# A change to a kernel

A Trainium2 kernel in raw Bass. Each change is traced through the code before it is run; then its result is given, and at the end why.

## The inputs

From the reference program:

~~~python
D_MODEL = 1024
BATCH = 1
SEQ = 2048
DEPTH = 2
GRID_W = 64
CTX_LEN = 256
D_MIX = 1024
FOUR_GROUPS = 4
FOUR_DIM = 64
D_FOUR = FOUR_GROUPS * FOUR_DIM
NA_HEADS = 6
NA_HEAD_DIM = 64
D_NA = NA_HEADS * NA_HEAD_DIM
NA_KH = 8
NA_KW = 16
GLA_HEADS = 4
GLA_DK = 48
GLA_DV = 96
D_GLA_K = GLA_HEADS * GLA_DK
D_GLA_V = GLA_HEADS * GLA_DV
GLA_RANK = 16
GLA_TAU = 16.0
GLA_CHUNK = 64
ROPE_BASE = 10000.0
EPS = 1e-6
IN_SIZES = (D_FOUR, D_FOUR, D_NA, D_NA, D_NA, D_NA, D_GLA_K, D_GLA_K, D_GLA_V, D_GLA_V, GLA_RANK, GLA_RANK)
D_IN = sum(IN_SIZES)
IN_SPLITS = tuple(int(s) for s in np.cumsum(IN_SIZES)[:-1])
_first_inputs = first_inputs
_narrow_inputs = first_inputs
DEPTH_2 = 1
N_HEADS = 8
HEAD_DIM = 64
ATTN_WIDTH = N_HEADS * HEAD_DIM
DILATIONS = ((128, 1), (512, 4), (2048, 16))
BLK = 128
ROPE_THETA = 10000.0
GMLP_GROUPS = 4
GMLP_WIDTH = D_MODEL // 2
GMLP_GROUP_DIM = GMLP_WIDTH // GMLP_GROUPS
CHUNK = 128
IN_COLS = 4 * ATTN_WIDTH + 3 * GMLP_WIDTH
def setup_inputs(seed=0):
    out = dict(first_inputs(seed))
    for name, value in second_inputs(seed + 1).items():
        if name != "x":
            out[name + "_2"] = value
    return out
def setup_inputs(seed=0):
    import zlib
    import numpy as np
    out = dict(_drawn_inputs(seed))
    spreads = {}
    factors = {'ctx': 3.016,
     'q_norm_2': 8.0,
     'k_norm_2': 8.0,
     'ln_v_g_2': 5.587,
     'ln_v_b_2': 6.109,
     'b_spatial_2': 2.918,
     'g_ple_2': 2.861,
     'b_ple_gate_2': 2.991}
    for name, (base, spread) in spreads.items():
        noise = np.random.default_rng([zlib.crc32(name.encode()), seed]).standard_normal(out[name].shape)
        drawn = base * np.exp(spread * noise) if base else spread * noise
        out[name] = __import__('jax').numpy.asarray(drawn.astype(out[name].dtype))
    for name, factor in factors.items():
        out[name] = (out[name] * factor).astype(out[name].dtype)
    return out
~~~

## The kernel

This version passes the check below. Parts that the changes do not touch are left out, as marked.

~~~python
import math
import numpy as np
import concourse.bass as bass
from concourse import mybir
from contextlib import contextmanager
F32 = mybir.dt.float32
F32R = mybir.dt.float32r
I32 = mybir.dt.int32
ALU = mybir.AluOpType
ACT = mybir.ActivationFunctionType
AX = mybir.AxisListType
D = 1024
# ... lines 13 to 19 left out
D_FOUR, D_NA, D_GK, D_GV = 256, 384, 192, 384
NA_H, NA_D = 6, 64
# ... lines 22 to 27 left out
TM = 1024 + D_NA + D_GV
# ... lines 29 to 35 left out
class Phase:
    def __init__(self, nc, name):
        self.nc, self.name = nc, name
    def sb(self, name, shape, dt=F32):
        return self.nc.alloc_sbuf_tensor(f"{self.name}_{name}", list(shape), dt)
    def ps(self, name, shape=(128, 512)):
        return self.nc.alloc_psum_tensor(f"{self.name}_{name}", list(shape), F32)
    def sem(self, name):
        return self.nc.alloc_semaphore(f"{self.name}_{name}")
# ... lines 45 to 60 left out
def ada_phase(nc, l, io, keep):
    with phase(nc, "ada") as P:
# ... lines 63 to 67 left out
        acc = [P.ps(f"acc{n}") for n in range(6)]
        tp = P.ps("tp")
# ... lines 70 to 73 left out
        with nc.Block() as block:
# ... lines 75 to 90 left out
            def _(pe):
# ... lines 92 to 99 left out
                for j in range(2 * KC):
                    last = nc.tensor.transpose(tp[:, 2 * j:2 * j + 2], arow[:, j * 128:(j + 1) * 128],
                                               keep["ident"][0:2, 0:2])
# ... lines 103 to 116 left out
def norm_transpose(P, nc, src, hT, ident, eps, groups, scale_of, shift_of, pre=None, copied=None):
# ... lines 118 to 124 left out
    tp = [P.ps(f"ntp{b}") for b in range(4)]
# ... lines 126 to 136 left out
    with nc.Block() as block:
        @block.sync
        def _(sp):
# ... lines 140 to 143 left out
            for g, n in enumerate(groups):
# ... lines 145 to 164 left out
        def act_evac(act, g):
            n = groups[g]
            for k in range(1, KC, 2):
# ... lines 168 to 172 left out
                act.activation(hT.hi[:, k, 512 * g:512 * g + 128 * n], tm[k % 4][:, 0:128 * n], ACT.Copy).then_inc(hi_ok[1], 1)
        @block.scalar
        def _(act):
            for g, n in enumerate(groups):
# ... lines 177 to 230 left out
        def _(pe):
            for g, n in enumerate(groups):
                pe.wait_ge(xn_ok, g + 1)
                for k in range(KC):
# ... lines 235 to 237 left out
                    for t in range(n):
                        last = nc.tensor.transpose(tp[k % 4][:, t * 128:(t + 1) * 128],
                                                   xb[g % 3][:, t, k * 128:(k + 1) * 128], ident[:, :])
                    last.then_inc(tp_ok, 1)
                nc.tensor.drain().then_inc(x_free, 1)
def project_cm(P, nc, hT, w, dst, n_chunks):
# ... lines 244 to 247 left out
    acc = [P.ps(f"acc{b}") for b in range(len(TT))]
# ... lines 249 to 259 left out
    with nc.Block() as block:
# ... lines 261 to 281 left out
        def _(pe):
            pe.drain().then_inc(mm_ok, 2 * len(TT))
            def body(i, j):
                c = 2 * i + j
                pe.wait_ge(w_ok, c + 2)
                for n, (t0, tn) in enumerate(TT):
# ... lines 288 to 294 left out
        def _(dve):
# ... lines 296 to 304 left out
            def body(i, j):
# ... lines 306 to 309 left out
                for n, (t0, tn) in enumerate(TT):
# ... lines 311 to 315 left out
        def _(act):
            act.drain().then_inc(ev_act, nA)
            def body(i, j):
                c = 2 * i + j
                act.wait_ge(z_out[j], 16 * i + 1)
                for n, (t0, tn) in enumerate(TT):
                    if n % 2:
                        act.wait_ge(mm_ok, len(TT) * (c + 2) + n + 1)
                        act.activation(zo[j][:, t0:t0 + tn], acc[n][:, 0:tn], ACT.Copy).then_inc(ev_act, 1)
            both(act, body)
def project_tm(P, nc, hT, w, dst, widths, funcs, tiles, heads=None):
# ... lines 327 to 330 left out
    acc = [P.ps(f"tacc{b}") for b in range(3)]
# ... lines 332 to 334 left out
    units = {n: u for u, n in enumerate(c * tiles + t for c in range(n_chunks) if funcs[c] is None for t in range(tiles))}
    mm_ok, ev = [P.sem(s) for s in ("tmm_ok", "tev")]
    with nc.Block() as block:
        @block.sync
        def _(sp):
# ... lines 340 to 347 left out
            for c in range(n_chunks):
                if c + 1 < n_chunks:
                    load(c + 1)
                for t in range(tiles):
                    n = c * tiles + t
                    if n in units:
                        heads.finished(sp, units[n])
# ... lines 355 to 375 left out
        def _(dve):
# ... lines 377 to 389 left out
            for c in range(n_chunks):
                for t in range(tiles):
# ... lines 392 to 394 left out
                    if n in units:
                        heads.dve(dve, units[n], acc[n % 3], zo[n % 3], ev, z_out[n % 3], 16 * (n // 3))
        @block.gpsimd
        def _(pool):
# ... lines 399 to 404 left out
            for c in range(n_chunks):
                for t in range(tiles):
# ... lines 407 to 409 left out
                    if n in units:
                        heads.pool(pool, units[n], zo[n % 3], z_out[n % 3], 16 * (n // 3))
        @block.scalar
        def _(act):
            if heads:
                heads.tables_act(act)
            for c in range(n_chunks):
                for t in range(tiles):
                    n = c * tiles + t
                    act.wait_ge(mm_ok, n + 1)
                    if n in units:
                        heads.act(act, units[n], acc[n % 3])
# ... lines 422 to 425 left out
class Neighbourhood:
    def __init__(self, P):
        self.q = P.sb("q", [128, 3, LT])
        self.kk = P.sb("k", [128, 3, LT])
        self.t2 = P.sb("t2", [128, NA_H, 15, GRID])
        self.ti = P.sb("ti", [128, NA_H, 9 * GRID + LC])
# ... lines 432 to 435 left out
    def load(self, eng, l, io):
# ... lines 437 to 442 left out
        for s in range(2):
            for h in range(NA_H):
# ... lines 445 to 458 left out
    def bias(self, nc, dve):
# ... lines 460 to 463 left out
        nc.vector.tensor_tensor(t2[:, :, :, :].rearrange("p h r c -> p (h r) c"), t2[:, :, :, :].rearrange("p h r c -> p (h r) c"),
                                self.cmask[:, None, :].to_broadcast([128, NA_H * 15, GRID]), ALU.add)
# ... lines 466 to 471 left out
def fourier_phase(nc, l, io, keep, na):
    with phase(nc, "four") as P:
# ... lines 474 to 483 left out
        acc = [P.ps(f"acc{b}") for b in range(6)]
        fx_in, w_in, d1_in, d2_in, w2_mm, w2_ok, ab_mm, ab_dve, ab_act, y_mm, y_ev, o_mm, o_ev = [P.sem(s) for s in (
            "fx_in", "w_in", "d1_in", "d2_in", "w2_mm", "w2_ok", "ab_mm", "ab_dve", "ab_act", "y_mm", "y_ev",
            "o_mm", "o_ev")]
# ... lines 488 to 493 left out
        with nc.Block() as block:
# ... lines 495 to 513 left out
            def _(pool):
                na.clear(nc, pool)
                na.scale(nc, pool)
                for n in range(NO):
                    pool.wait_ge(o_ev, n + 1)
                    if n < 16:
                        dst = io["mix"][0:LX, 0:256].rearrange("(a b c) d -> b a c d", a=16, b=16)[n, :, :, :]
                        pool.dma_start(dst, fo[n % 3][:, :]).then_inc(o_out[n % 3], 16)
                    else:
                        pool.dma_start(io["mix"][LX + (n - 16) * 128:LX + (n - 15) * 128, 0:256],
                                       fo[n % 3][:, :]).then_inc(o_out[n % 3], 16)
                for j in range(3):
                    pool.wait_ge(o_out[j], 16 * (NO // 3))
            @block.tensor
            def _(pe):
                pe.wait_ge(w_in, 32)
                for m in range(2):
                    for cs in range(2):
                        for k in range(2):
                            last = nc.tensor.matmul(acc[m][:, cs * 256:(cs + 1) * 256], dch[:, cs, k, m * 128:(m + 1) * 128],
                                                    wf[:, k, :], start=(k == 0), stop=(k == 1))
                last.then_inc(w2_mm, 1)
                pe.wait_ge(w2_ok, 1)
                pe.wait_ge(fx_in, 16)
                for t in range(NAB):
                    if t >= 2:
                        pe.wait_ge(ab_act if t % 2 else ab_dve, t // 2)
                    for k in range(2):
                        lhs = fx[:, k, t:LX:N2] if t < N2 else fx[:, k, LX + (t - N2) * 128:LX + (t - N2 + 1) * 128]
                        last = nc.tensor.matmul(acc[2 + t % 2][:, :], lhs, w2[:, k, :], start=(k == 0), stop=(k == 1))
                    last.then_inc(ab_mm, 1)
                pe.wait_ge(d1_in, 16)
                pe.wait_ge(ab_dve, NAB // 2)
                pe.wait_ge(ab_act, NAB // 2)
                for t in range(N2):
                    if t >= 2:
                        pe.wait_ge(y_ev, t - 1)
                    b = acc[4 + t % 2]
                    nc.tensor.matmul(b[:, 0:256], d1[:, t, 0, :], ab[:, t, 0:256], start=True, stop=False)
                    nc.tensor.matmul(b[:, 0:256], d1[:, t, 2, :], ab[:, t, 256:512], start=False, stop=True)
                    nc.tensor.matmul(b[:, 256:512], d1[:, t, 1, :], ab[:, t, 0:256], start=True, stop=False)
                    nc.tensor.matmul(b[:, 256:512], d1[:, t, 0, :], ab[:, t, 256:512], start=False, stop=True).then_inc(y_mm, 1)
                pe.wait_ge(d2_in, 32)
                for n in range(NO):
                    if n >= 2:
                        pe.wait_ge(o_ev, n - 1)
                    b = acc[n % 2]
                    if n < 16:
                        pe.wait_ge(yi_in[n // 4], 16)
                        nc.tensor.matmul(b[:, 0:256], d2[:, 0, :], ab[:, n, 0:256], start=True, stop=False)
                        last = nc.tensor.matmul(b[:, 0:256], d2[:, 1, :], ab[:, n, 256:512], start=False, stop=True)
                    else:
                        for k in range(2):
                            for cs in range(2):
                                last = nc.tensor.matmul(b[:, 0:256], dc[:, cs, k, (n - 16) * 128:(n - 15) * 128],
                                                        ab[:, N2 + k, cs * 256:(cs + 1) * 256],
                                                        start=(k + cs == 0), stop=(k + cs == 2))
                    last.then_inc(o_mm, 1)
            @block.vector
            def _(dve):
                dve.wait_ge(w2_mm, 1)
                nc.vector.tensor_copy(w2[:, 0, :], acc[0][:, :])
                nc.vector.tensor_copy(w2[:, 1, :], acc[1][:, :]).then_inc(w2_ok, 1)
                for t in range(0, NAB, 2):
                    dve.wait_ge(ab_mm, t + 1)
                    nc.vector.tensor_copy(ab[:, t, :], acc[2][:, :]).then_inc(ab_dve, 1)
                na.bias(nc, dve)
                for n in range(NO):
                    dve.wait_ge(o_mm, n + 1)
                    if n >= 3:
                        dve.wait_ge(o_out[n % 3], 16 * (n // 3))
                    nc.vector.tensor_copy(fo[n % 3][:, :], acc[n % 2][:, 0:256]).then_inc(o_ev, 1)
            @block.scalar
            def _(act):
                for t in range(1, NAB, 2):
                    act.wait_ge(ab_mm, t + 1)
                    act.activation(ab[:, t, :], acc[3][:, :], ACT.Copy).then_inc(ab_act, 1)
                for t in range(N2):
                    act.wait_ge(y_mm, t + 1)
                    if t >= 4:
                        act.wait_ge(y_out[t % 4], 16 * (t // 4))
                    act.activation(yo[t % 4][:, :], acc[4 + t % 2][:, :], ACT.Copy).then_inc(y_ev, 1)
def neighbourhood_phase(nc, l, io, keep, na):
    with phase(nc, "na") as P:
# ... lines 598 to 612 stand in the diff
            w0 = min(max(2 * i - 4, 0), ROWS - KH)
            inner = 2 <= i < ROWS // 2 - 2
            tiles.append((128 * i, w0, 9 if inner else 8, w0 - 2 * i + 7, inner))
        for i in range(LC // 128):
# ... lines 617 to 622 stand in the diff
            out = [(0, j, 128, j * 128, w0 // 2 + j) for j in range(wl // 128)]
            out += [(1, j, 128, wl + j * 128, NX + j) for j in range(2)]
            if wl % 128:
                out.append((1, 2, 64, wl - 64, w0 // 2 + wl // 128))
            return out
        with nc.Block() as block:
            @block.sync
            def _(sp):
                sp.dma_start(v[:, :, :], io["ztm"][:, 1024:1024 + D_NA].rearrange("(t p) c -> p t c", p=128)).then_inc(v_in, 16)
                for i, t in enumerate(tiles):
                    sp.wait_ge(o_ev, i + 1)
                    sp.dma_start(io["mix"][t[0]:t[0] + 128, 256:640], o[i % 2][:, :]).then_inc(o_out[i % 2], 16)
                for j in range(2):
                    sp.wait_ge(o_out[j], 16 * (len(tiles) // 2))
            @block.tensor
            def _(pe):
                def score_pair(p):
                    i, c = units[2 * p][0], units[2 * p][1] // 2
                    tok, w0, nr, _, _ = tiles[i]
                    if p >= 1:
                        pe.wait_ge(m_ok, 2 * p)
                    wl = nr * GRID
                    spans = [(a, min(a + 512, wl), w0 * GRID + a) for a in range(0, wl, 512)] + [(wl, wl + 256, LX)]
                    for a, b, k0 in spans:
                        for h in range(2):
                            last = nc.tensor.matmul(sp_ps[h][:, a:b], q[64 * h:64 * h + 64, c, tok:tok + 128],
                                                    kk[64 * h:64 * h + 64, c, k0:k0 + b - a], start=True, stop=True)
                    last.then_inc(s_mm, 1)
                def transposes(n):
                    i, h = units[n]
                    pe.wait_ge(e_ok, n + 1)
                    ks = key_tiles(i)
                    if n >= 1:
                        pe.wait_ge(ta_ev, n)
                    local = [x for x in ks if x[0] == 0]
                    for _, j, nk, c0, _ in local:
                        last = nc.tensor.transpose(tpa[0:nk, j * 128:(j + 1) * 128], s_sb[n % 3][:, c0:c0 + nk], keep["ident"][:, :])
                    (last if local else pe.drain()).then_inc(ta_mm, 1)
                    if n >= 1:
                        pe.wait_ge(tb_ev, n)
                    for bk, j, nk, c0, _ in ks:
# ... lines 664 to 691 stand in the diff
                    i, h = units[n]
                    _, _, nr, b0, inner = tiles[i]
                    wl = nr * GRID
                    dve.wait_ge(s_mm, n // 2 + 1)
                    if n >= 3:
                        dve.wait_ge(tb_mm, n - 2)
                    ps, ss, m = sp_ps[h % 2], s_sb[n % 3], st[:, i % 2, h, :]
                    if inner:
                        nc.vector.tensor_tensor_reduce(out=ss[:, 0:wl + 256], in0=ps[:, 0:wl + 256], in1=ti[:, h, :], scale=-1.0,
                                                       scalar=HIGHEST, op0=ALU.add, op1=ALU.min, accum_out=m[:, 1:2]).then_inc(m_ok, 1)
                        return
                    if nr:
                        bias = t2[:, h, b0:b0 + nr, :].rearrange("p r c -> p (r c)")
                        nc.vector.tensor_tensor_reduce(out=ss[:, 0:wl], in0=ps[:, 0:wl], in1=bias, scale=-1.0, scalar=HIGHEST,
                                                       op0=ALU.add, op1=ALU.min, accum_out=m[:, 0:1])
                        dve.drain()
                    nc.vector.tensor_scalar(ss[:, wl:wl + 256], ps[:, wl:wl + 256], -1.0, m[:, 0:1] if nr else HIGHEST,
                                            ALU.mult, ALU.min, accum_out=m[:, 1:2]).then_inc(m_ok, 1)
# ... lines 710 to 740 stand in the diff
                    i, h = units[n]
                    w = tiles[i][2] * GRID + 256
                    act.wait_ge(m_ok, n + 1)
                    if h == 0 and i >= 2:
                        act.wait_ge(o_ev, i - 1)
# ... lines 746 to 763 stand in the diff
    order = [fwd, list(range(NCH - 1, LX // CH - 1, -1)) + list(range(LX // CH - 1, -1, -1))]
    TT = [(i * 512, min(512, LT - i * 512)) for i in range((LT + 511) // 512)]
    with phase(nc, "gla") as P:
        perm = P.sb("perm", [128, 128])
        mask = P.sb("mask", [128, 2, 128], I32)
        start = P.sb("start", [128, LT])
        wa = P.sb("wa", [64, 256])
        ba = P.sb("ba", [128, 4])
        z = P.sb("z", [64, LT])
        q = P.sb("q", [128, LT])
        k = P.sb("k", [128, LT])
        v = P.sb("v", [128, NT, 2 * GDV])
        b = [P.sb(f"b{d}", [128, LT]) for d in range(2)]
        t1 = [P.sb(f"t{d}", [128, LT]) for d in range(2)]
        cs, sn = t1[0][:, 0:LX], t1[1][:, 0:LX]
        qd = [P.sb(f"qd{d}", [128, LT]) for d in range(2)]
        kd = [P.sb(f"kd{d}", [128, LT]) for d in range(2)]
        kt = [P.sb(f"kt{d}", [128, NT, 128]) for d in range(2)]
        eb = P.sb("eb", [128, 2, NCH])
        S = P.sb("S", [128, 2, NCH, GDV])
        at = P.sb("at", [128, 2, 2, 128])
        asum = [P.sb(f"asum{j}", [128, 2, 128]) for j in range(2)]
        o = [P.sb(f"o{j}", [128, 2 * GDV]) for j in range(2)]
        bank = [P.ps(f"bank{n}") for n in range(8)]
        turn = lambda d, n: bank[(5 * d + n) % 8]
        ups = [[bank[2 * p + j] for j in range(2)] for p in range(2)]
        aps = [[bank[2 * j + h] for h in range(2)] for j in range(2)]
        ops = [[bank[4 + 2 * j + h] for h in range(2)] for j in range(2)]
        UB = 5
        batches = [range(s0, min(s0 + UB, NCH - 1)) for s0 in range(0, NCH - 1, UB)]
        NB = len(batches)
        names = ("perm_in", "cst_in", "q_in", "k_in", "v_in", "rot_mm", "rot_ev", "qk_ok", "g_mm", "abs_ok", "min_ok", "ln_ok", "b_ok",
                 "exp_q", "exp_k", "end_ok", "exp_e", "qd_ok", "kd_ok", "kte_ok", "kt_mm", "kt_dve", "kt_act", "u_mm", "s_ok",
                 "a_mm", "a_ok", "o_mm", "o_ok")
        m = {n: P.sem(n) for n in names}
        o_out = [P.sem(f"o_out{j}") for j in range(2)]
        KG = (NT + 3) // 4
        KD, KA = (KG + 1) // 2, KG // 2
        def group(g):
            return range(4 * g, min(4 * g + 4, NT))
        def store(sp, g):
            hh, n = g // NT, g % NT
            sp.wait_ge(m["o_ok"], g + 1)
            sp.dma_start(io["mix"][n * 128:(n + 1) * 128, 640 + hh * 192:640 + (hh + 1) * 192],
                         o[g % 2][:, :]).then_inc(o_out[g % 2], 16)
        with nc.Block() as block:
            @block.sync
            def _(sp):
                def load_qk(hh):
                    sp.dma_start(q[:, :], io["zcm"][8 + hh, :, :]).then_inc(m["q_in"], 16)
                    sp.dma_start(cs, io["rope_cs"][:, 0, :]).then_inc(m["k_in"], 16)
                    sp.dma_start(sn, io["rope_cs"][:, 1, :]).then_inc(m["k_in"], 16)
                    sp.dma_start(k[:, :], io["zcm"][10 + hh, :, :]).then_inc(m["k_in"], 16)
                sp.dma_start(perm[:, :], io["rope_perm"]).then_inc(m["perm_in"], 16)
                load_qk(0)
                for dst, src in ((mask[:, :, :], io["gla_mask"]), (start[:, :], io["chunk_start"]),
                                 (wa[:, :], io["w_alpha"][bass.ds(l, 1), :, :].rearrange("a p n -> p (a n)")),
                                 (ba[:, :], io["b_alpha"][bass.ds(l, 1), :, :].rearrange("a p n -> p (a n)")),
                                 (z[0:RANK, :], io["zcm"][8, GDK:64, :]), (z[32:32 + RANK, :], io["zcm"][8, 64 + GDK:128, :])):
                    sp.dma_start(dst, src).then_inc(m["cst_in"], 16)
                for hh in range(2):
                    if hh:
                        sp.wait_ge(m["kt_mm"], 2 * KG)
                        sp.wait_ge(m["kd_ok"], 2)
                        sp.wait_ge(m["qd_ok"], 2)
                        load_qk(1)
                        for n in range(NT):
                            store(sp, n)
                    c0 = 1024 + D_NA + hh * 2 * GDV
                    sp.dma_start(v[:, :, :], io["ztm"][:, c0:c0 + 2 * GDV].rearrange("(t p) c -> p t c", p=128)).then_inc(m["v_in"], 16)
                for n in range(NT, 2 * NT):
                    store(sp, n)
                for j in range(2):
                    sp.wait_ge(o_out[j], 16 * NT)
            @block.tensor
            def _(pe):
                def products(g):
                    n = g % NT
                    if g >= 2:
                        pe.wait_ge(m["a_ok"], g - 1)
# ... lines 844 to 850 left out
                for hh in range(2):
# ... lines 852 to 855 left out
                    for w, src in enumerate((q, k)):
# ... lines 857 to 864 left out
                    for d in range(2):
                        for n, (a, w) in enumerate(TT):
# ... lines 867 to 876 left out
                    for d in range(2):
                        r = 2 * hh + d
                        pe.wait_ge(m["kte_ok"], r + 1)
                        for g in range(KG):
# ... lines 881 to 883 left out
                            for t in group(g):
                                last = nc.tensor.transpose(turn(d, g)[:, (t - 4 * g) * 128:(t - 4 * g + 1) * 128],
                                                           t1[d][:, t * 128:(t + 1) * 128], keep["ident"][:, :])
# ... lines 887 to 889 left out
                    pe.wait_ge(m["v_in"], 16 * (hh + 1))
                    for i, steps in enumerate(batches):
# ... lines 892 to 906 left out
                    for n in range(NT):
# ... lines 908 to 913 left out
                        for h in range(2):
                            oc = ops[g % 2][h][:, 0:GDV]
                            nc.tensor.matmul(oc, asum[g % 2][:, h, :], v[:, n, h * GDV:(h + 1) * GDV],
                                             start=True, stop=False, skip_group_check=True)
                            for cc in range(2):
                                for d in range(2):
                                    c = 2 * n + cc
                                    last = nc.tensor.matmul(ops[g % 2][h][64 * cc:64 * cc + 64, 0:GDV],
                                                            qd[d][64 * h:64 * h + 64, c * 64:(c + 1) * 64],
                                                            S[64 * h:64 * h + 64, d, c, :], start=False, stop=(d == 1),
                                                            skip_group_check=True)
                        last.then_inc(m["o_mm"], 1)
            @block.vector
            def _(dve):
# ... lines 928 to 930 left out
                for hh in range(2):
                    dve.wait_ge(m["q_in"], 16 * (hh + 1))
                    dve.wait_ge(m["k_in"], 48 * (hh + 1))
                    for w, x in enumerate((q, k)):
# ... lines 935 to 944 left out
                    for d in range(2):
                        r = 2 * hh + d
                        dve.wait_ge(m["abs_ok"], r + 1)
                        for n, (a, w) in enumerate(TT):
# ... lines 949 to 975 left out
                    for i, steps in enumerate(batches):
# ... lines 977 to 1006 left out
            def _(act):
                for hh in range(2):
                    for d in range(2):
# ... lines 1010 to 1013 left out
                        for n, (a, w) in enumerate(TT):
# ... lines 1015 to 1030 left out
                    for d in range(2):
                        r = 2 * hh + d
                        for g in range(1, KG, 2):
                            act.wait_ge(m["kt_mm"], KG * r + g + 1)
                            n = len(group(g))
                            act.activation(kt[d][:, 4 * g:4 * g + n, :],
                                           turn(d, g)[:, 0:128 * n].rearrange("p (a b) -> p a b", b=128), ACT.Copy).then_inc(m["kt_act"], 1)
                    for n in range(NT):
# ... lines 1039 to 1042 left out
                        for h in range(2):
                            last = act.activation(o[g % 2][:, h * GDV:(h + 1) * GDV], ops[g % 2][h][:, 0:GDV], ACT.Copy)
                        last.then_inc(m["o_ok"], 1)
def out_phase(nc, l, io, keep):
    with phase(nc, "out") as P:
# ... lines 1048 to 1058 left out
        tp = [[P.ps(f"tp{j}{h}") for h in range(2)] for j in range(2)]
        acc = [[P.ps(f"acc{j}{h}") for h in range(2)] for j in range(2)]
        w_in, ss_ok, sr_ok, m_ok, t_mm, t_dve, t_act, y_mm, y_ok, x_ok = [P.sem(s) for s in (
            "w_in", "ss_ok", "sr_ok", "m_ok", "t_mm", "t_dve", "t_act", "y_mm", "y_ok", "x_ok")]
# ... lines 1063 to 1067 left out
        with nc.Block() as block:
            @block.sync
            def _(sp):
# ... lines 1071 to 1074 left out
                for t in range(NT):
                    rows = slice(t * 128, (t + 1) * 128)
                    if t >= 2:
                        sp.wait_ge(m_ok, t - 1)
# ... lines 1079 to 1098 left out
            def _(dve):
                def mixed(t):
# ... lines 1101 to 1114 left out
                    nc.vector.tensor_tensor(g, g, sq[:, :, :], ALU.mult).then_inc(m_ok, 1)
# ... lines 1116 to 1153 left out
            def _(act):
# ... lines 1155 to 1158 left out
                for k in range(KC):
                    act.wait_ge(raw_in[k], 16)
                    act.activation(w.hi[:, k, :], raw[k][:, :], ACT.Copy).then_inc(w_hi, 1)
                for t in range(NT):
# ... lines 1163 to 1165 left out
                    act.activation(mT[t % 2].hi[:, 4:8, :], tp[t % 2][1][:, :].rearrange("p (a b) -> p a b", b=128), ACT.Copy).then_inc(t_act, 1)
# ... lines 1167 to 1169 left out
            def _(pe):
                def transposes(t):
                    pe.wait_ge(m_ok, t + 1)
                    if t >= 2:
                        pe.wait_ge(t_dve, t - 1)
                    for k in range(KC):
                        last = nc.tensor.transpose(tp[t % 2][k // 4][:, (k % 4) * 128:(k % 4 + 1) * 128],
                                                   mx[t % 2][:, k * 128:(k + 1) * 128], keep["ident"][:, :])
                    last.then_inc(t_mm, 1)
# ... lines 1179 to 1191 left out
class HeadNormRope:
    def __init__(self, P, nc, io, keep):
        self.nc, self.io, self.keep = nc, io, keep
# ... lines 1195 to 1218 left out
    def tables_dve(self, dve):
# ... lines 1220 to 1234 left out
        for w, (turn, add) in enumerate(((0.25, math.pi / 2), (0.0, 0.0))):
# ... lines 1236 to 1320 left out
def branch_phase(nc, io, keep, fw):
    blocks = []
    for br, r in enumerate((1, 4, 16)):
# ... lines 1324 to 1329 left out
    use = {}
    def add(kind, i):
        use[(kind, i)] = len(steps)
# ... lines 1333 to 1341 left out
    for u, (kind, i) in enumerate(steps):
        g = i if kind == "p" else 4 * (i - 1)
        first.setdefault(g, []).append(u)
    with phase(nc, "br") as P:
# ... lines 1346 to 1352 left out
        pt = [P.sb(f"pt{j}", [128, 4, 128]) for j in range(2)]
        nm = P.sb("nm", [128, 2, 2])
        o = [P.sb(f"o{j}", [128, ORW]) for j in range(2)]
        S = [[P.ps(f"S{h}{j}") for j in range(2)] for h in range(2)]
        T = [P.ps(f"T{j}") for j in range(2)]
        O = [P.ps(f"O{j}") for j in range(2)]
        band_in, s_mm, m_ok, n_ok, e_ok, t_mm, pv_mm, o_ev = [P.sem(s) for s in (
            "band_in", "s_mm", "m_ok", "n_ok", "e_ok", "t_mm", "pv_mm", "o_ev")]
# ... lines 1361 to 1372 left out
        with nc.Block() as block:
            @block.sync
            def _(sp):
# ... lines 1376 to 1383 left out
                for n in range(NB):
# ... lines 1385 to 1388 left out
                    sp.wait_ge(o_ev, n + 1)
# ... lines 1390 to 1393 left out
            def _(pe):
                def transposes(u):
                    kind, i = steps[u]
                    if u >= 2:
                        pe.wait_ge(ev[u % 2], u // 2)
                    if kind == "p":
                        pe.wait_ge(e_ok, i + 1)
                        hs = halves(i // 4)
                        for h in range(2):
                            for w in hs:
                                last = nc.tensor.transpose(T[u % 2][:, (2 * h + w) * 128:(2 * h + w + 1) * 128],
                                                           s_sb[i % 2][:, h, w * 128:(w + 1) * 128], keep["ident"][:, :])
                    else:
                        pe.wait_ge(ld[i % 3], 16 * (i // 3 + 1))
                        o0 = 0 if kind == "q" else 512
                        for c in range(4):
                            last = nc.tensor.transpose(T[u % 2][:, c * 128:(c + 1) * 128],
                                                       x[i % 3][:, o0 + c * 128:o0 + (c + 1) * 128], keep["ident"][:, :])
                    last.then_inc(t_mm, 1)
                def scores(g):
# ... lines 1414 to 1417 left out
                    if g >= 2:
                        pe.wait_ge(m_ok, g - 1)
# ... lines 1420 to 1423 left out
                    last.then_inc(s_mm, 1)
                def values(g):
                    n, p = g // 4, g % 4
                    wait_evac(pe, use[("p", g)])
                    if p == 0:
                        pe.wait_ge(v_ok, n + 1)
                    if p == 0 and n >= 2:
                        pe.wait_ge(o_ev, n - 1)
                    hs = halves(n)
                    for h in range(2):
                        for w in hs:
                            last = nc.tensor.matmul(O[n % 2][:, p * 128:(p + 1) * 128], pt[g % 2][:, 2 * h + w, :],
                                                    vp[(n - 1 + w) % 4][:, p, 64 * h:64 * h + 128],
                                                    start=(w == hs[0] and h == 0), stop=(w == 1 and h == 1))
                    last.then_inc(pv_mm, 1)
# ... lines 1439 to 1441 left out
                for g in range(NG + 1):
# ... lines 1443 to 1447 left out
                    if g >= 1:
                        values(g - 1)
            @block.gpsimd
            def _(pool):
# ... lines 1452 to 1455 left out
                for n in range(NB):
                    pool.wait_ge(ld[n % 3], 16 * (n // 3 + 1))
                    if n >= 4:
                        pool.wait_ge(pv_mm, 4 * (n - 2))
# ... lines 1460 to 1463 left out
            def take(eng, copy, u):
# ... lines 1465 to 1467 left out
                if kind == "p":
                    if i >= 2:
                        eng.wait_ge(pv_mm, i - 1)
                    if len(halves(i // 4)) == 2:
                        copy(pt[i % 2][:, :, :], src).then_inc(ev[u % 2], 1)
                    else:
                        copy(pt[i % 2][:, 1::2, :], src[:, 1::2, :]).then_inc(ev[u % 2], 1)
                else:
                    if i >= 2:
                        eng.wait_ge(s_mm, 4 * (i - 1))
                    copy((qT[i % 2] if kind == "q" else kT[i % 3])[:, :, :], src).then_inc(ev[u % 2], 1)
            @block.vector
            def _(dve):
                def maxima(g):
                    n, p = g // 4, g % 4
                    dve.wait_ge(s_mm, g + 1)
# ... lines 1484 to 1492 left out
                    dve.drain().then_inc(m_ok, 1)
                    if g >= 2:
                        dve.wait_ge(e_ok, g - 1)
# ... lines 1496 to 1507 left out
            def _(act):
                def exps(g):
# ... lines 1510 to 1517 left out
                    last.then_inc(e_ok, 1)
                take_ = lambda u: take(act, lambda d, s: act.activation(d, s, ACT.Copy), u)
                take_(1)
                exps(0)
                for g in range(NG + 1):
# ... lines 1523 to 1527 left out
                    if g and g % 4 == 0:
                        n = g // 4 - 1
                        act.wait_ge(pv_mm, 4 * (n + 1))
                        act.activation(o[n % 2][:, 0:512], O[n % 2][:, :], ACT.Copy).then_inc(o_ev, 1)
def last_phase(nc, io, keep, fw):
    with phase(nc, "fin") as P:
# ... lines 1534 to 1557 left out
        accO = [P.ps(f"accO{i}") for i in range(2)]
        accG = [P.ps(f"accG{i}") for i in range(2)]
        accP = [P.ps(f"accP{i}") for i in range(2)]
        TD, TE = P.ps("TD"), P.ps("TE")
# ... lines 1562 to 1575 left out
        with nc.Block() as block:
# ... lines 1577 to 1610 left out
            def _(pe):
# ... lines 1612 to 1616 left out
                def spread(src, key):
                    banks_free(key)
                    for k in range(KC):
                        last = nc.tensor.transpose((TD if k < 4 else TE)[:, (k % 4) * 128:(k % 4 + 1) * 128],
                                                   src[:, k * 128:(k + 1) * 128], keep["ident"][:, :])
# ... lines 1622 to 1625 left out
                for g in range(4):
                    last = nc.tensor.transpose(TD[:, g * 128:(g + 1) * 128], ws[:, g, :], keep["ident"][:, :])
                last.then_inc(m["wsT_mm"], 1)
                for t in range(-2, NX + 1):
# ... lines 1630 to 1661 left out
                    if ok(t + 2):
# ... lines 1663 to 1669 left out
                        for k in range(2):
                            last = nc.tensor.transpose(TE[:, k * 128:(k + 1) * 128], pl[u % 2][:, k * 128:(k + 1) * 128], keep["ident"][:, :])
# ... lines 1672 to 1780 left out
            def _(act):
                for t in range(-2, NX + 1):
# ... lines 1783 to 1791 left out
                    if ok(t + 1):
# ... lines 1793 to 1796 left out
                        act.activation(mT.hi[:, 4:8, :], TE[:, :].rearrange("p (a b) -> p a b", b=128), ACT.Copy)
                        act.activation(mTf[:, :, :], TE[:, :].rearrange("p (a b) -> p a b", b=128), ACT.Copy).then_inc(m["e_ev"], 1)
# ... lines 1799 to 1801 left out
                    if ok(t):
                        act.wait_ge(m["e_mm"], idx[("hn", t)] + 1)
                        for k in range(4, KC):
                            last = act.activation(hT[:, k, :], TE[:, (k - 4) * 128:(k - 3) * 128], ACT.Copy, scale=gp[:, k:k + 1])
                        last.then_inc(m["e_ev"], 1)
                    if ok(t + 2):
# ... lines 1808 to 1813 left out
                        act.activation(plT[u % 4][:, :, :], TE[:, 0:256].rearrange("p (a b) -> p a b", b=128), ACT.Copy).then_inc(m["e_ev"], 1)
def second_block(nc, io, keep):
    with nc.cleanup_on_exit():
# ... lines 1817 to 1825 left out
        with phase(nc, "nt2") as P:
            norm_transpose(P, nc, io["xres"][0:LX, :], hT, keep["ident"], keep["eps"], [4] * 4,
                           lambda k, g: gin[:, k:k + 1], lambda k, g: 0.0, pre=(io["norm_f"], True))
        with phase(nc, "tz") as P:
            order = [2, 0, 1, 3, 4, 5, 6]
            project_tm(P, nc, hT, lambda c: io["w_in2"][order[c], :, :, :],
                       lambda c, t: io["z2"][t * 128:(t + 1) * 128, order[c] * 512:(order[c] + 1) * 512],
                       [512] * 7, [ACT.Copy] + [None] * 2 + [ACT.Silu] * 2 + [ACT.Gelu_apprx_tanh] * 2, NX,
# ... lines 1834 to 1838 left out
def first_layer(nc, l, io, keep):
    ada_phase(nc, l, io, keep)
    with nc.cleanup_on_exit():
        hT = Split(nc.alloc_sbuf_tensor, "hT", [128, KC, LT])
        with phase(nc, "nt") as P:
            norm_transpose(P, nc, io["xres"], hT, keep["ident"], keep["eps"], [4, 4, 4, 4, 2],
# ... lines 1845 to 1849 left out
        with phase(nc, "tm") as P:
            project_tm(P, nc, hT,
                       lambda c: io["w_gate" if c < 2 else "w_val"][bass.ds(l * 2 + c % 2, 1), :, :, :].rearrange("a p k m -> p (a k) m"),
                       lambda c, t: io["ztm"][t * 128:(t + 1) * 128, (c * 512 if c < 2 else 256 + c * 384):(c * 512 + 512 if c < 2 else 640 + c * 384)],
                       [512, 512, 384, 384], [ACT.Silu] * 2 + [ACT.Copy] * 2, NT)
# ... lines 1855 to 1860 left out
def program(nc, io):
    keep = {
        "ident": nc.alloc_sbuf_tensor("ident", [128, 128], F32),
        "eps": nc.alloc_sbuf_tensor("eps", [128, 1], F32),
        "shift": nc.alloc_sbuf_tensor("shift", [128, KC, 2], F32),
        "scale": nc.alloc_sbuf_tensor("scale", [128, KC, 2], F32),
        "copied": nc.alloc_semaphore("copied"),
    }
    with phase(nc, "start") as P:
        ident_in, eps_ok = P.sem("ident_in"), P.sem("eps_ok")
        with nc.Block() as block:
            @block.sync
            def _(sp):
                sp.dma_start(keep["ident"][:, :], io["ident"]).then_inc(ident_in, 16)
# ... lines 1875 to 1884 left out
def laid_out(a):
# ... lines 1886 to 1889 left out
    fx, fg, nq, nk, nv, ng, gq, gk, gv, gg, zf, zb = (w[:, :, at[i]:at[i + 1]] for i in range(12))
# ... lines 1891 to 1896 left out
    cm = np.concatenate([fx, nq, nk, gqz, heads_padded(gk)], -1)
# ... lines 1898 to 1927 left out
def shape_tables():
    f8, f4 = np.float64, np.float32
    t = {"ident": np.eye(128, dtype=f4)}
# ... lines 1931 to 1974 left out
def build(nc, arrays, debug=()):
    io = {n: nc.dram_tensor(f"in_{n}", v.shape, mybir.dt.from_np(v.dtype), kind="ExternalInput").ap()
          for n, v in arrays.items()}
    scratch = {"xres": [LT, D], "gates": [2, D], "zcm": [CM, 128, LT], "ztm": [LT, TM], "mix": [LT, D],
               "four_y": [N1 * N2, 512], "rpb_pad": [NA_H * 15, 64, 128], "z2": [LX, WB], "branch": [3, LX, ORW]}
# ... lines 1980 to 1991 left out
~~~

## The check

Each version is built for the chip and then run in the instruction-level simulator with its race detector on. The run must end, and the outputs must be finite and agree with the reference within bounds. A version can fail by a data race, a semaphore race, a deadlock, NaN or inf, wrong values, a read of memory that it has not written, or a refusal by the build. The simulator fills memory that was never written with NaN and refuses most reads of bytes that still belong to an earlier tile.

## Change 1, to the kernel above

~~~diff
--- before.py
+++ after.py
@@ -598,15 +598,16 @@
         q, kk, t2, ti = na.q, na.kk, na.t2, na.ti
         v = P.sb("v", [128, NT, D_NA])
         s_sb = [P.sb(f"s{j}", [128, 832]) for j in range(3)]
-        pt = [P.sb(f"pt{j}", [128, 7, 128]) for j in range(2)]
+        pt = [P.sb(f"pt{j}", [128, 2, 7, 128]) for j in range(2)]
+        ot = [P.sb(f"ot{j}", [128, 128]) for j in range(2)]
         st = P.sb("st", [128, 2, NA_H, 4])
         rd = P.sb("rd", [128, 2, NA_H])
         o = [P.sb(f"o{j}", [128, D_NA]) for j in range(2)]
         sp_ps = [P.ps(f"sp{j}", (128, 1024)) for j in range(2)]
         tpa, tpb = P.ps("tpa"), P.ps("tpb")
-        ops = [P.ps(f"ops{j}") for j in range(2)]
-        (v_in, s_mm, m_ok, e_ok, ta_mm, tb_mm, ta_ev, tb_ev, pv_mm, o_ev) = [P.sem(s) for s in (
-            "v_in", "s_mm", "m_ok", "e_ok", "ta_mm", "tb_mm", "ta_ev", "tb_ev", "pv_mm", "o_ev")]
+        ops, otp = P.ps("ops"), P.ps("otp")
+        (v_in, s_mm, m_ok, e_ok, ta_mm, tb_mm, ta_ev, tb_ev, pv_mm, ot_ev, back_mm, pz_ok, o_ev) = [P.sem(s) for s in (
+            "v_in", "s_mm", "m_ok", "e_ok", "ta_mm", "tb_mm", "ta_ev", "tb_ev", "pv_mm", "ot_ev", "back_mm", "pz_ok", "o_ev")]
         o_out = [P.sem(f"o_out{j}") for j in range(2)]
         tiles = []
         for i in range(ROWS // 2):
@@ -617,6 +618,8 @@
             tiles.append((LX + 128 * i, 0, 0, 0, False))
         units = [(i, h) for i in range(len(tiles)) for h in range(NA_H)]
         NU = len(units)
+        NP = NU // 2
+        NPT = NA_H // 2
         def key_tiles(i):
             _, w0, nr, _, _ = tiles[i]
             wl = nr * GRID
@@ -664,28 +667,41 @@
                         if bk == 1:
                             last = nc.tensor.transpose(tpb[0:nk, j * 128:(j + 1) * 128], s_sb[n % 3][:, c0:c0 + nk], keep["ident"][:, :])
                     last.then_inc(tb_mm, 1)
-                def values(n):
-                    i, h = units[n]
-                    pe.wait_ge(ta_ev, n + 1)
-                    pe.wait_ge(tb_ev, n + 1)
-                    if h == 0 and i >= 2:
-                        pe.wait_ge(o_ev, i - 1)
+                def values(p):
+                    i, c = units[2 * p][0], p % NPT
+                    pe.wait_ge(ta_ev, 2 * p + 2)
+                    pe.wait_ge(tb_ev, 2 * p + 2)
+                    if p >= 1:
+                        pe.wait_ge(ot_ev, p)
                     ks = key_tiles(i)
-                    for m, (bk, j, nk, _, vt) in enumerate(ks):
-                        last = nc.tensor.matmul(ops[i % 2][:, h * 64:(h + 1) * 64], pt[n % 2][0:nk, 4 * bk + j, :],
-                                                v[0:nk, vt, h * 64:(h + 1) * 64], start=(m == 0), stop=(m == len(ks) - 1))
+                    for m, (bk, j, _, _, vt) in enumerate(ks):
+                        for h in range(2):
+                            last = nc.tensor.matmul(otp[64 * h:64 * h + 64, 0:128],
+                                                    v[:, vt, (2 * c + h) * 64:(2 * c + h + 1) * 64], pt[p % 2][:, h, 4 * bk + j, :],
+                                                    start=(m == 0), stop=(m == len(ks) - 1), skip_group_check=True)
                     last.then_inc(pv_mm, 1)
+                def back(p):
+                    i, c = units[2 * p][0], p % NPT
+                    pe.wait_ge(ot_ev, p + 1)
+                    if c == 0 and i >= 1:
+                        pe.wait_ge(o_ev, i)
+                    nc.tensor.transpose(ops[:, c * 128:(c + 1) * 128], ot[p % 2][:, :], keep["ident"][:, :]).then_inc(back_mm, 1)
                 pe.wait_ge(na.k_in, 16)
                 score_pair(0)
-                for n in range(NU + 1):
-                    if n % 2 == 0 and n + 2 < NU:
-                        score_pair(n // 2 + 1)
-                    if n < NU:
-                        transposes(n)
-                    if n == 1:
+                for p in range(NP + 2):
+                    if p + 1 < NP:
+                        score_pair(p + 1)
+                    if p < NP:
+                        transposes(2 * p)
+                    if p >= 2:
+                        back(p - 2)
+                    if p == 1:
                         pe.wait_ge(v_in, 16)
-                    if n >= 1:
-                        values(n - 1)
+                        pe.wait_ge(pz_ok, 1)
+                    if 1 <= p <= NP:
+                        values(p - 1)
+                    if p < NP:
+                        transposes(2 * p + 1)
             @block.vector
             def _(dve):
                 def softmax_max(n):
@@ -710,31 +726,34 @@
                 def probs_out(n):
                     i, h = units[n]
                     dve.wait_ge(ta_mm, n + 1)
-                    if n >= 2:
-                        dve.wait_ge(pv_mm, n - 1)
+                    if n >= 4:
+                        dve.wait_ge(pv_mm, n // 2 - 1)
                     if tiles[i][2]:
-                        nc.vector.tensor_copy(pt[n % 2][:, 0:4, :], tpa[:, :].rearrange("p (a b) -> p a b", b=128)).then_inc(ta_ev, 1)
+                        nc.vector.tensor_copy(pt[n // 2 % 2][:, n % 2, 0:4, :], tpa[:, :].rearrange("p (a b) -> p a b", b=128)).then_inc(ta_ev, 1)
                     else:
                         dve.drain().then_inc(ta_ev, 1)
                 def out(i):
-                    dve.wait_ge(pv_mm, NA_H * (i + 1))
+                    dve.wait_ge(back_mm, NPT * (i + 1))
                     dve.wait_ge(e_ok, NA_H * (i + 1))
                     if i >= 2:
                         dve.wait_ge(o_out[i % 2], 16 * (i // 2))
                     nc.vector.reciprocal(rd[:, i % 2, :], st[:, i % 2, :, 3])
                     dve.drain()
                     nc.vector.tensor_tensor(o[i % 2][:, :].rearrange("p (h d) -> p h d", d=64),
-                                            ops[i % 2][:, 0:D_NA].rearrange("p (h d) -> p h d", d=64),
+                                            ops[:, 0:D_NA].rearrange("p (h d) -> p h d", d=64),
                                             rd[:, i % 2, :, None].to_broadcast([128, NA_H, 64]), ALU.mult).then_inc(o_ev, 1)
+                for j in range(2):
+                    last = nc.vector.memset(pt[j][64:128, :, 6, :], 0.0)
+                last.then_inc(pz_ok, 1)
                 softmax_max(0)
                 softmax_max(1)
-                for n in range(NU + 1):
+                for n in range(NU + 4):
                     if n + 2 < NU:
                         softmax_max(n + 2)
                     if n < NU:
                         probs_out(n)
-                    if n >= 2 and (n - 1) % NA_H == NA_H - 1:
-                        out((n - 1) // NA_H)
+                    if n >= NA_H and (n - 4) % NA_H == NA_H - 1:
+                        out((n - 4) // NA_H)
             @block.scalar
             def _(act):
                 def exps(n):
@@ -746,18 +765,26 @@
                     m = st[:, i % 2, h, :]
                     act.activation(s_sb[n % 3][:, 0:w], s_sb[n % 3][:, 0:w], ACT.Exp, scale=-1.0, bias=m[:, 1:2],
                                    accum_out=m[:, 3:4]).then_inc(e_ok, 1)
+                def values_out(p):
+                    act.wait_ge(pv_mm, p + 1)
+                    if p >= 2:
+                        act.wait_ge(back_mm, p - 1)
+                    act.activation(ot[p % 2][:, :], otp[:, 0:128], ACT.Copy).then_inc(ot_ev, 1)
                 exps(0)
                 for n in range(NU):
                     if n + 1 < NU:
                         exps(n + 1)
+                    if n % 2 and n >= 2:
+                        values_out(n // 2 - 1)
                     act.wait_ge(tb_mm, n + 1)
-                    if n >= 2:
-                        act.wait_ge(pv_mm, n - 1)
+                    if n >= 4:
+                        act.wait_ge(pv_mm, n // 2 - 1)
                     ks = key_tiles(units[n][0])
-                    last = act.activation(pt[n % 2][:, 4:6, :], tpb[:, 0:256].rearrange("p (a b) -> p a b", b=128), ACT.Copy)
+                    last = act.activation(pt[n // 2 % 2][:, n % 2, 4:6, :], tpb[:, 0:256].rearrange("p (a b) -> p a b", b=128), ACT.Copy)
                     if ks[-1][2] == 64:
-                        last = act.activation(pt[n % 2][0:64, 6, :], tpb[0:64, 256:384], ACT.Copy)
+                        last = act.activation(pt[n // 2 % 2][0:64, n % 2, 6, :], tpb[0:64, 256:384], ACT.Copy)
                     last.then_inc(tb_ev, 1)
+                values_out(NP - 1)
 def gla_phase(nc, l, io, keep):
     NCC = LC // CH
     fwd = list(range(LX // CH, NCH)) + list(range(LX // CH))
~~~

### Trace

1. The diff, hunk by hunk.
- Allocation: `pt[j]` grows to `[128, 2, 7, 128]`; new `ot[j]`; `ops` becomes one PSUM tile; `otp` is new; new semaphores `ot_ev`, `back_mm`, `pz_ok`.
- Constants `NP = NU // 2` and `NPT = 3`.
- PE: `values(p)` handles a head pair into `otp`, transposed; `back(p)` transposes `ot` into `ops`; the loop is reordered by pairs.
- DVE: `probs_out` gets new slots and a new `pv_mm` wait; `out` waits on `back_mm`; slot 6 is zeroed; the loop tail is longer.
- ACT: `values_out(p)` copies `otp` to `ot`; the `pt` writes get new slots and waits.

2. Space. PSUM: `sp_ps` takes 2 tiles of 1024 fp32, so 4 banks; `tpa`, `tpb`, `ops`, `otp` take 4. The total is 8, as before. SBUF grows by 7168 bytes for `pt` and 1024 for `ot`. The visible large tiles (q, k, v at 27648 each with LT = 2304, t2 23040, ti 19968, s 9984, pt 14336) come to about 150 KiB per partition, far from the limit.

3. Values. `otp[64h+d, q]` sums `v[k, (2c+h)*64+d] * pt[k, q]` over 128 partitions. lhsT is `[128, 64]`, rhs is `[128, 128]`, and the output starts at partition 0 or 64, a legal column position. `back` gives `ops[q, c*128+64h+d]`, which is head 2c+h. With p = 4: units 8 and 9, i = 1, heads 2 and 3, c = 4 % 3 = 1. This matches `out`'s `(h d)` view.

4. Do the interleaved groups destroy each other? For m = 0, h = 0 starts on partitions 0-63, then h = 1 starts on 64-127 of the same bank. The Trainium skill's PSUM page says `first_mm` clears bits over the bank times only the quadrants written, and groups in different quadrants are independent. Quadrants 0-1 and 2-3 are disjoint, so h = 0 at m = 1 still accumulates. Both matmuls use all rows, so no two row tiles meet in one bank.

5. Does the full-K read meet unwritten bytes? Inner tiles have nr = 9, wl = 576: local slots 0-3, then slots 4, 5, and `(1, 2, 64, ...)`, slot 6. ACT writes `[0:64]` of slot 6 only. The upper half comes from `memset(pt[j][64:128, :, 6, :], 0.0)` for both j and both h. PE waits `pz_ok` at p = 1, before `values(0)`. No later writer touches that half. The extra `v` rows are loaded whole under `v_in`, so finite times zero adds nothing. For nr = 8 slot 6 is not named by `key_tiles`; for nr = 0 only slots 4 and 5 are. The reads are covered.

6. Reuse of `pt`. Writers for unit n wait `pv_mm >= n // 2 - 1` from n = 4. At n = 4 and 5 that is 1, so `values(0)` is done with `pt[0]`. At n = 107 it is 52, so `values(51)` is done, the previous user of `pt[1]`. Before `values(p)`, `ta_ev` and `tb_ev` reach 2p+2, covering both units.

7. Reuse of `otp` and `ot`. `values(p)` waits `ot_ev >= p`, so `values_out(p-1)` has read the bank. `values_out(p)` waits `pv_mm >= p+1` and `back_mm >= p-1`, so `back(p-2)` has read `ot[p % 2]`. `back(p)` waits `ot_ev >= p+1`. No engine pair meets in this bank.

8. Is the single `ops` bank safe against DVE's read? `out(i)` waits `back_mm >= 3(i+1)`, so all three transposes are in. `back(3i)` waits `o_ev >= i` for i >= 1, so `out(i-1)` has finished reading. The later backs of that tile follow in PE order. Transposes accumulate nothing, so clearing bits across the bank is harmless.

9. `st` reuse: ACT's `exps` at h = 0 waits `o_ev >= i-1`, meaning `out(i-2)` has read column 3 of that parity. `s_sb` still follows `tb_mm >= n-2`, which is `transposes(n-3)`. `tpa` and `tpb` keep their `ta_ev`/`tb_ev` waits of n, with n still ascending on PE as 2p, then 2p+1.

10. Can the new order lock? First trips: p = 0 issues `score_pair(1)`, which needs `m_ok` 2 from `softmax_max(0)` and `(1)`; then `transposes(0)` and `(1)`. p = 1: `score_pair(2)` needs `m_ok` 4. `softmax_max(3)` runs at DVE n = 1 after `probs_out(0)` and needs `tb_mm` 1, already given. `transposes(2)` needs `e_ok` 3 and `ta_ev`, `tb_ev` 2, all following from trip 0. `values(0)` follows.

11. Middle trip, p = 5: `back(3)` needs `ot_ev` 4 and `o_ev` 1. `values_out(3)` sits at ACT n = 9 and needs `pv_mm` 4, which `values(3)` gave at p = 4, and `back_mm` 2, given at p = 3. `exps(10)` before it needs `softmax_max(10)` at DVE n = 8, whose scores were issued at p = 4. `out(0)` runs at DVE n = 9: it needs `back_mm` 3, from `back(2)` at p = 4, after `probs_out(9)`, whose `transposes(9)` ends trip 4. All are earlier on PE.

12. `exps(12)` at ACT n = 11 waits `o_ev` 1, which `out(0)` at DVE n = 9 supplies without anything later from ACT. Then ACT runs `values_out(4)`, needing `values(4)` of p = 5. `values(5)` and `back(4)` at p = 6 wait for it. The pattern repeats every three pairs.

13. Last trips, 18 tiles, NU = 108, NP = 54. The ACT loop reaches `values_out(52)` at n = 107, then `values_out(53)` after the loop. PE runs `values(53)` and `back(52)` at p = 54, `back(53)` at p = 55. DVE's final `out(17)` is at n = 111, inside `range(NU + 4)`; the `n >= NA_H` guard excludes n = 3. `o_ev` reaches 18, and the store loop ends.

14. Semaphores: every new one has a single incrementing engine, and waits use rising thresholds. `pz_ok` rides the second memset; the first precedes it on DVE, a strict FIFO queue. Is that completion too? The DVE completion fence also follows at `probs_out(0)`'s `ta_ev` and `softmax_max`'s increments, all before `values(0)`. Both memsets are long past by then.

15. Weighing: no fault was found in banks, counts, shapes or coverage. The riskiest new access is the full 128-row read of `pt` slot 6, closed by the memset with `pe.wait_ge(pz_ok, 1)`; second is the interleaved start in `otp`, closed by the quadrant rule. A pass is expected.

Verdict before the run: it passes the check (chance of passing: 88 in 100).

### Result

The version passed the check. It also gave the right result on a Trainium2 chip.

## Why change 1 passed

A near version failed with a data race:

~~~text
PsumBankConflict: PSUM bank conflict (core 0): DVE READ(na_ops0) and the earlier PE WRITE(na_ops0) both use PSUM bank 6, partitions 0-31, and nothing orders them: the earlier instruction is PE instruction #3673 and engine DVE is only synchronized with PE instructions through #3657.
Prior Instruction I-4875 :  PE Matmult wait:S[na_ot_ev]>=3 out=[dt.float32@na_ops0_set+384:[[512, 64], [1, 128]]] in=[dt.float32@na_pt0_set:[[1792, 128], [1, 128]], dt.float32@na_v_set+128:[[6912, 128], [1, 64]]] start_tensor_calc=True stop_tensor_calc=False tile_size=(128, 64) tile_position=(0, 0) 
[cut]
~~~

From that version to this one:

~~~diff
--- before.py
+++ after.py
@@ -606,5 +606,5 @@
         sp_ps = [P.ps(f"sp{j}", (128, 1024)) for j in range(2)]
         tpa, tpb = P.ps("tpa"), P.ps("tpb")
-        ops = [P.ps(f"ops{j}") for j in range(2)]
+        ops, otp = P.ps("ops"), P.ps("otp")
         (v_in, s_mm, m_ok, e_ok, ta_mm, tb_mm, ta_ev, tb_ev, pv_mm, ot_ev, back_mm, pz_ok, o_ev) = [P.sem(s) for s in (
             "v_in", "s_mm", "m_ok", "e_ok", "ta_mm", "tb_mm", "ta_ev", "tb_ev", "pv_mm", "ot_ev", "back_mm", "pz_ok", "o_ev")]
@@ -672,10 +672,10 @@
                     pe.wait_ge(ta_ev, 2 * p + 2)
                     pe.wait_ge(tb_ev, 2 * p + 2)
-                    if p >= 2:
-                        pe.wait_ge(ot_ev, p - 1)
+                    if p >= 1:
+                        pe.wait_ge(ot_ev, p)
                     ks = key_tiles(i)
                     for m, (bk, j, _, _, vt) in enumerate(ks):
                         for h in range(2):
-                            last = nc.tensor.matmul(ops[p % 2][64 * h:64 * h + 64, D_NA:D_NA + 128],
+                            last = nc.tensor.matmul(otp[64 * h:64 * h + 64, 0:128],
                                                     v[:, vt, (2 * c + h) * 64:(2 * c + h + 1) * 64], pt[p % 2][:, h, 4 * bk + j, :],
                                                     start=(m == 0), stop=(m == len(ks) - 1), skip_group_check=True)
@@ -684,7 +684,7 @@
                     i, c = units[2 * p][0], p % NPT
                     pe.wait_ge(ot_ev, p + 1)
-                    if c == 0 and i >= 2:
-                        pe.wait_ge(o_ev, i - 1)
-                    nc.tensor.transpose(ops[i % 2][:, c * 128:(c + 1) * 128], ot[p % 2][:, :], keep["ident"][:, :]).then_inc(back_mm, 1)
+                    if c == 0 and i >= 1:
+                        pe.wait_ge(o_ev, i)
+                    nc.tensor.transpose(ops[:, c * 128:(c + 1) * 128], ot[p % 2][:, :], keep["ident"][:, :]).then_inc(back_mm, 1)
                 pe.wait_ge(na.k_in, 16)
                 score_pair(0)
@@ -741,5 +741,5 @@
                     dve.drain()
                     nc.vector.tensor_tensor(o[i % 2][:, :].rearrange("p (h d) -> p h d", d=64),
-                                            ops[i % 2][:, 0:D_NA].rearrange("p (h d) -> p h d", d=64),
+                                            ops[:, 0:D_NA].rearrange("p (h d) -> p h d", d=64),
                                             rd[:, i % 2, :, None].to_broadcast([128, NA_H, 64]), ALU.mult).then_inc(o_ev, 1)
                 for j in range(2):
@@ -770,5 +770,5 @@
                     if p >= 2:
                         act.wait_ge(back_mm, p - 1)
-                    act.activation(ot[p % 2][:, :], ops[p % 2][:, D_NA:D_NA + 128], ACT.Copy).then_inc(ot_ev, 1)
+                    act.activation(ot[p % 2][:, :], otp[:, 0:128], ACT.Copy).then_inc(ot_ev, 1)
                 exps(0)
                 for n in range(NU):
~~~

The easiest place to break is the PSUM bank of the transposed products. The race checker compares bank and partitions, not columns, as its message shows: `DVE READ(na_ops0)` against a PE write at `na_ops0_set+384`. The PSUM skill page gives the same rule: two engines in one bank × quadrant collide even at disjoint columns.

In the near version `values(p)` wrote `ops[p % 2][..., D_NA:D_NA + 128]`, while `out(i)` read columns `0:D_NA` of `ops[i % 2]`. The quoted matmul waits `na_ot_ev` >= 3 and reads `na_v_set+128`, so p = 4, c = 1, h = 0. The DVE reader is `out(0)`, since the next DVE read of `ops[0]` is `out(2)`, whose `back_mm` 9 comes after `values(4)` on PE: `out(0)` waits for `back_mm` 3, given by `back(2)`, and `values(4)` follows later on PE with no wait on `o_ev` of its own, since `back(3)` asks for `o_ev` only from i = 2.

Here `ops, otp = P.ps("ops"), P.ps("otp")` separates the two. `otp` is touched only by PE and ACT, ordered by `pe.wait_ge(ot_ev, p)` and `act.wait_ge(pv_mm, p + 1)`. `ops` is touched only by `back` and `out`, ordered by `back_mm` and by `if c == 0 and i >= 1: pe.wait_ge(o_ev, i)`. The near version on a chip: not run.

The trace in hindsight. The forecast was right. Steps 7 and 8 decided it: they follow each of the two banks, its writer, its reader and both waits, which is exactly where the near version failed. Step 14's doubt about the first memset closes more firmly than stated: `softmax_max(0)` has `nr` = 8, so its explicit `dve.drain()` follows the memsets, and `score_pair(1)` waits `m_ok` 2 before `values(0)`. The chip run supports the quadrant rule of step 4 and the half-zeroed slot 6 of step 5. The tile counts in steps 2 and 13 take 18 tiles from the printed sizes, since the definitions of `ROWS`, `NT` and `LT` are left out. Step 15 ranks slot 6 as riskiest, though the near failure lay in the bank that steps 7 and 8 treat.

To carry over. When a change gives a PSUM tile a second use, list every engine touching that bank, whatever the columns, and find a wait in both directions for each pair. A separate bank with fewer buffers also needs its reuse waits tightened, as `ot_ev` and `o_ev` are here.
